# A change to a kernel

A Trainium2 kernel in raw Bass. Each change is traced through the code before it is run; then its result is given, and at the end why.

## The inputs

From the reference program:

~~~python
D_MODEL = 1024
BATCH = 1
SEQ = 512
DEPTH = 2
CHUNK = 64
HEAD_DIM = 64
D_MIX = D_MODEL
FOX_HEADS = 4
FOX_W = FOX_HEADS * HEAD_DIM
QUERY_BLOCK = 128
S5_CH = 256
S5_GROUP = 16
S5_GROUPS = S5_CH // S5_GROUP
S5_STATE = 64
S5_LAM_RE_MAX = -1e-4
RET_HEADS = 4
RET_W = RET_HEADS * HEAD_DIM
SWA_HEADS = 4
SWA_KV_HEADS = 2
SWA_Q_W = SWA_HEADS * HEAD_DIM
SWA_KV_W = SWA_KV_HEADS * HEAD_DIM
SWA_WINDOW = 128
SWA_WIN_CHUNKS = SWA_WINDOW // CHUNK
ROPE_THETA = 10000.0
D_FF = 2816
PLE_DIM = 256
RMS_EPS = 1e-6
IN_SPLITS = (FOX_W, FOX_W, FOX_W, FOX_HEADS, S5_CH, RET_W, RET_W, RET_W, RET_W, SWA_Q_W, SWA_KV_W, SWA_KV_W)
D_IN = 3 * FOX_W + FOX_HEADS + S5_CH + 4 * RET_W + SWA_Q_W + 2 * SWA_KV_W
kernel_name = "hybrid_parallel_heads_streaming_encoder"
~~~

The reference program's inputs, by name, type and shape:

~~~text
x: float32 [1, 512, 1024]
p: float32 [2, 1, 512, 256]
norm_ff1: float32 [2, 1024]
w1_ff1: float32 [2, 1024, 2816]
w3_ff1: float32 [2, 1024, 2816]
w2_ff1: float32 [2, 2816, 1024]
norm_mix: float32 [2, 1024]
w_in: float32 [2, 1024, 2564]
fox_b_f: float32 [2, 4]
fox_q_gain: float32 [2, 64]
fox_k_gain: float32 [2, 64]
s5_lam_re: float32 [2, 16, 64]
s5_lam_im: float32 [2, 16, 64]
s5_log_dt: float32 [2, 16]
s5_b_re: float32 [2, 16, 64, 16]
s5_b_im: float32 [2, 16, 64, 16]
s5_c_re: float32 [2, 16, 16, 64]
s5_c_im: float32 [2, 16, 16, 64]
s5_d: float32 [2, 256]
s5_w_glu: float32 [2, 256, 256]
s5_b_glu: float32 [2, 256]
swa_q_gain: float32 [2, 64]
swa_k_gain: float32 [2, 64]
swa_sinks: float32 [2, 4]
w_out: float32 [2, 1024, 1024]
norm_ff2: float32 [2, 1024]
w1_ff2: float32 [2, 1024, 2816]
w3_ff2: float32 [2, 1024, 2816]
w2_ff2: float32 [2, 2816, 1024]
norm_ple: float32 [2, 1024]
w_ple_gate: float32 [2, 1024, 1024]
w_ple_proj: float32 [2, 256, 1024]
~~~

## The kernel

This version passes the check below. Parts that the changes do not touch are left out, as marked.

~~~python
from contextlib import ExitStack
import math
import numpy as np
import concourse.bass as bass
from concourse import mybir
F32 = mybir.dt.float32
F32R = mybir.dt.float32r
I32 = mybir.dt.int32
ALU = mybir.AluOpType
ACT = mybir.ActivationFunctionType
AXX = mybir.AxisListType.X
P = 128
DEPTH = 2
# ... lines 14 to 16 left out
KD = D // P
NF = FF // P
HD = 64
NB = T // P
EPS = 1e-6
NEG = -1.0e30
SLOTS = 4
RAWS = 2
W2_CUTS = ((0, 8), (8, 15), (15, 22))
U_FFA, U_FFB, U_IN, U_OUT, U_PLE = 2 * NF, 3 * KD, 20, KD, 12
BASE = {}
_n = 0
for _name, _units in (("ffa0", U_FFA), ("ffb0", U_FFB), ("in", U_IN), ("out", U_OUT),
                      ("ffa1", U_FFA), ("ffb1", U_FFB), ("ple", U_PLE)):
    BASE[_name] = _n
# ... lines 32 to 35 left out
Z_ORDER = ["su0", "su1", "fq0", "fq1", "fk0", "fk1", "aq0", "aq1", "ak0", "fv0", "rq0", "fv1", "rq1",
           "av0", "rk0", "rv0", "rk1", "rv1", "rg0", "rg1"]
Z_KEEP = ["su0", "su1", "fq0", "fq1", "fk0", "fk1", "aq0", "aq1", "ak0", "rq0", "rq1", "rk0", "rk1",
          "rg0", "rg1"]
# ... lines 40 to 53 stand in the diff
DT, RR, SIN, COS, LRE, RED, TH, N0, LBR, LBI, Q0, Q1, Q2, KR, KI = range(15)
MAGIC = 1.5 * 2.0 ** 23
TWO_PI = (6.28125, 0.0019350051879882812, 2.0 * math.pi - 6.28125 - 0.0019350051879882812)
# ... lines 57 to 63 stand in the diff
    _n += _w
NPAR = _n
class Signal:
    def __init__(self, sem, per_layer, before=0, by=1):
        self.sem, self.per, self.before, self.by, self.count = sem, per_layer, before, by, 0
    def inc(self, times=1):
        self.count += times
        return self.sem, self.by
    def at(self, layer, k):
        return self.sem, layer * (self.per * self.by) + (self.before + k) * self.by
def unit_tiles(u):
    for f in range(2):
        if BASE[f"ffb{f}"] <= u < BASE[f"ffb{f}"] + U_FFB:
            lo, hi = W2_CUTS[(u - BASE[f"ffb{f}"]) % 3]
            return hi - lo
    return 4 if u >= BASE["ple"] + KD else 8
def fox_cols(i):
    return P * i * (i + 1) // 2
# ... lines 82 to 99 stand in the diff
        if name in NORMED:
            later.append(("zsq", name))
        if name == "ak0":
            later += [("rows",)] + [("scale", x) for x in NORMED] + [("swap", x) for x in ROPED[:3]]
        if name in ROPED[3:]:
            later.append(("swap", name))
        if n % 2 == 1 and n // 2 < NS5:
            if n // 2 + 1 < NS5:
# ... lines 108 to 126 stand in the diff
        self.last, self.closed, self.bank, self.before, self.number, self.turn = [None] * 8, [0] * 8, {}, {}, {}, 0
    def claim(self, key, bank, closes=True):
        assert key not in self.bank, key
        self.bank[key], self.before[key] = bank, self.last[bank]
        self.last[bank] = key
        if closes:
            self.closed[bank] += 1
            self.number[key] = self.closed[bank]
    def rotate(self, key, closes=True):
        self.claim(key, self.turn % 3, closes)
        self.turn += 1
def plan_banks():
# ... lines 139 to 146 left out
    for st in mixer_order():
        kind = st[0]
        if kind == "z":
            b.rotate(st, closes=False)
        elif kind in ("vturn", "flogit", "scale", "swap"):
# ... lines 152 to 154 left out
        elif kind == "zsq" and st[1] == NORMED[0]:
            b.claim(("rows",), 3, closes=False)
        elif kind == "s5in":
            b.claim(("s5re", st[1]), 4)
# ... lines 159 to 164 stand in the diff
        elif kind == "scores":
            for i in range(NB):
                b.claim(("scores", st[1], i), i)
        elif kind == "turn" and JOBS[st[1]][0] != "ret":
            for i in range(NB):
                b.claim(("turn", st[1], i), 4 + i % 2, closes=False)
# ... lines 171 to 179 stand in the diff
    for dt in range(KD):
        b.claim(("gate", dt), 4 + dt % 2, closes=False)
        b.claim(("proj", dt), 6 + dt % 2, closes=(dt % 2 == 0))
    return b
def trunk_kernel(nc, x_t, p_t, w13, w2, w_in, w_out, w_gate, w_proj, w_f, params, s5_b, s5_c, s5_glu, rope,
                 decay, masks, squares, rows, decay_sel, out):
    banks = plan_banks()
    order = mixer_order()
    with ExitStack() as ctx:
        at = [16512]
# ... lines 190 to 198 left out
        ROW = 4 * T
# ... lines 200 to 207 left out
        ssq = sb("ssq", [P, T])
        sq = sb("sq", [P, 2, T])
        sqr = sb("sqr", [P, 4, P])
        ident, ones, swap, head_ones = (sqr[:, i, :] for i in range(4))
        par_all = sb("par_all", [P, DEPTH, NPAR])
        par = sb("par", [P, NPAR])
# ... lines 214 to 225 left out
        dec = place("dec", [P, 4, T], m_off)
# ... lines 227 to 233 left out
        yh = place("yh", [P, KD, T], o, F32R)
        yl = place("yl", [P, KD, T], o + KD * ROW, F32R)
# ... lines 236 to 242 left out
        s5c = place("s5c", [P, 3, NS5, 32], o2 + ROW)
# ... lines 244 to 262 left out
        fsum = place("fsum", [68, T], o)
# ... lines 264 to 271 left out
        turned = [place(f"turned{i}", [P, NB, T], x_off + 80 * P + i * 4 * ROW) for i in range(2)]
        mask_t = place("mask_t", [P, T + 2 * P], x_off + 80 * P + 8 * ROW)
# ... lines 274 to 281 stand in the diff
        apart_pool = ctx.enter_context(nc.semaphore("apart_pool"))
        def signal(name, per_layer, before=0, by=1):
            signals.append(Signal(ctx.enter_context(nc.semaphore(name)), per_layer, before, by))
            return signals[-1]
        raw_full = [signal(f"raw_full{i}", UNITS // RAWS, by=16) for i in range(RAWS)]
        w_split_hi = signal("w_split_hi", UNITS)
        w_ready = signal("w_ready", UNITS, before=RAWS)
# ... lines 289 to 301 stand in the diff
        tup_ready = signal("tup_ready", 2 * NF)
        silu_ready = signal("silu_ready", 2 * NF)
# ... lines 304 to 308 left out
        dec_in = signal("dec_in", 1, by=16)
# ... lines 310 to 328 left out
        s5_used = signal("s5_used", NS5)
# ... lines 330 to 343 left out
        yrsq_ready = signal("yrsq_ready", 2)
        yroot_ready = signal("yroot_ready", 2)
        rgs_ready = signal("rgs_ready", 2)
        yn_ready = signal("yn_ready", 2)
        yh_ready = signal("yh_ready", KD)
        y_ready = signal("y_ready", KD)
# ... lines 350 to 356 left out
        reader = {("norm", nm): (root_ready, i + 1) for i, nm in enumerate(("ff0", "mix", "ff1", "ple"))}
# ... lines 358 to 365 left out
        for i in range(2):
            reader[("s5y", i)] = (yd_ready, i + 1)
            reader[("glu", i)] = (sig_ready, i + 1)
            reader[("rstat", i)] = (yroot_ready, i + 1)
        for i in range(NB):
# ... lines 371 to 377 stand in the diff
            reader[("proj", i)] = (pm_ready, i + 1)
        for f in range(2):
# ... lines 380 to 422 left out
        def _(pool):
            pool.sem_inc(w_ready.sem, RAWS)
            def split_unit(L, first, i, per, j, tiles, times=1):
                raw, hi, lo = w_raw[j % RAWS], w_hi[j % SLOTS], w_lo[j % SLOTS]
# ... lines 427 to 429 left out
            def feed_forward(L, f):
# ... lines 431 to 433 left out
                with pool.Fori(0, 2) as i:
                    for j in range(12):
                        lo, hi = W2_CUTS[j % 3]
                        split_unit(L, BASE[f"ffb{f}"], i, 12, j, hi - lo, 2)
            def phases(L, s):
                if s == 0:
                    pool.wait_ge(*s5_par.at(L, 2))
                if s >= 2:
                    pool.wait_ge(*s5_used.at(L, s - 1))
                for table, dst in ((ph_sin, s5sin), (ph_cos, s5cos)):
                    nc.gpsimd.tensor_tensor(
                        dst[:, s % 2, :].bitcast(I32).rearrange("p (c j) -> p c j", c=8),
                        table[:, :, s].unsqueeze(1).broadcast_to([P, 8, 64]),
                        ph_chunk[:, :, s].unsqueeze(2).broadcast_to([P, 8, 64]),
                        ALU.add).then_inc(*phase_ready.inc())
            with pool.Fori(0, DEPTH) as L:
                feed_forward(L, 0)
# ... lines 451 to 459 stand in the diff
                for j in range(U_PLE):
# ... lines 461 to 467 stand in the diff
                if banks.before[key]:
                    sig, k = reader[banks.before[key]]
                    pe.wait_ge(*sig.at(L, k))
# ... lines 471 to 493 stand in the diff
                    for j in range(4):
                        key = ("ffa", f, j)
# ... lines 496 to 517 left out
            def scores(L, n):
# ... lines 519 to 580 left out
            def mixers(L):
                for st in order:
# ... lines 583 to 630 left out
                    elif kind == "vturn":
# ... lines 632 to 634 left out
                        for b in range(NB):
                            mm = nc.tensor.transpose(ps[:, P * b:P * b + P], v_tmp[:, P * b:P * b + P], ident)
                        close(mm, st)
                    elif kind == "zsq":
# ... lines 639 to 642 left out
                        mm = nc.tensor.matmul(psum[3][0:14, :], head_sum[t], sq[:, t % 2, :], start=(t == 0),
# ... lines 644 to 650 left out
                    elif kind == "swap":
                        ps = open_bank(L, st)
                        if st[1] in NORMED:
                            pe.wait_ge(*scaled_ready.at(L, NORMED.index(st[1]) + 1))
                        else:
                            pe.wait_ge(*z_ready.at(L, Z_ORDER.index(st[1]) + 1))
                        close(nc.tensor.matmul(ps[:], swap, z[st[1]][:], start=True, stop=True), st)
                    elif kind == "scores":
                        n = st[1]
                        if n == 0:
# ... lines 661 to 687 stand in the diff
                    unit(L, BASE["ple"] + dt, dt, ps[:], xh, xl, 0, KD, True, True, x_done(L, 3) if dt == 0 else None)
                    if dt == 0:
                        norm(L, "ple", 3)
                pe.wait_ge(*p_ready.at(L, 1))
                for q in range(4):
                    pe.wait_ge(*w_ready.at(L, BASE["ple"] + KD + q + 1))
                    for e in range(2):
                        key = ("proj", 2 * q + e)
                        ps = open_bank(L, key)
                        for k in range(2):
                            for n, (w, x) in enumerate(((w_hi, ph), (w_hi, pl), (w_lo, ph))):
                                mm = nc.tensor.matmul(ps[:], w[q % SLOTS][:, 2 * e + k, :], x[:, k, :],
                                                      start=(k == 0 and n == 0), stop=(k == 1 and n == 2))
                        if e:
                            mm.then_inc(*unit_done.inc())
                        else:
                            close(mm, key)
        @block.scalar
        def _(act):
# ... lines 707 to 729 stand in the diff
                act.wait_ge(*unit_done.at(L, u + i * per + 1 - SLOTS))
                nc.scalar.activation(w_hi[u % SLOTS][:, 0:tiles, :], w_raw[u % RAWS][:, 0:tiles, :], ACT.Copy)\
                    .then_inc(*w_split_hi.inc(times))
            def root(L, name):
                ps = full(L, ("norm", name))
                nc.scalar.activation(rstd[:], ps[:], ACT.Sqrt, bias=EPS, scale=1.0 / D).then_inc(*root_ready.inc())
# ... lines 736 to 753 left out
            def y_high(L, i, src):
                nc.scalar.activation(yh[:, Y_TILE[i], :], src, ACT.Copy).then_inc(*yh_ready.inc())
            def mixers(L):
                act.wait_ge(*unit_done.at(L, BASE["in"]))
# ... lines 758 to 764 left out
                n_y = 0
                for st in order:
                    kind = st[0]
                    if kind == "z":
# ... lines 769 to 775 stand in the diff
                        act.wait_ge(*s5_par.at(L, 2))
# ... lines 777 to 783 stand in the diff
                        after(nc.scalar.activation(f, fsum[:], ACT.Abs))
                        after(nc.scalar.activation(f, f, ACT.Exp, scale=-1.0))
                        nc.scalar.activation(f, f, ACT.Ln, bias=1.0).then_inc(*fln_ready.inc())
# ... lines 787 to 792 left out
                    elif kind == "zsq":
                        t = NORMED.index(st[1])
                        act.wait_ge(*z_ready.at(L, Z_ORDER.index(st[1]) + 1))
# ... lines 796 to 810 left out
                    elif kind == "scores":
                        n = st[1]
                        if n == 0:
# ... lines 814 to 821 stand in the diff
                        if JOBS[n][0] == "swa":
                            nc.scalar.activation(st_m[:, 16:20], st_m[:, 4:8], ACT.Exp,
                                                 bias=par[:, PAR["sinks"]][:, hd:hd + 1])
                        for i in range(NB):
                            c0, w = (fox_cols(i), P * (i + 1)) if JOBS[n][0] == "fox" else \
                                (swa_cols(i), P * min(i + 1, 2))
                            ins = nc.scalar.activation(prob[m % 2][:, c0:c0 + w], prob[m % 2][:, c0:c0 + w], ACT.Exp,
                                                       bias=st_m[:, 4 + i:5 + i], accum_out=st_m[:, 8 + i:9 + i])
                        ins.then_inc(*exp_ready.inc())
                    elif kind == "turn" and JOBS[st[1]][0] != "ret":
# ... lines 832 to 835 left out
                        for i in range(NB):
                            act.wait_ge(*turn_done.at(L, NB * m + i + 1))
                            blocks = i + 1 if JOBS[n][0] == "fox" else min(i + 1, 2)
                            first = 0 if JOBS[n][0] == "fox" else 2 - blocks
                            nc.scalar.activation(turned[n % 2][:, first:first + blocks, P * i:P * i + P],
                                                 psum[4 + i % 2][:, 0:P * blocks].rearrange("p (b c) -> p b c", c=P),
                                                 ACT.Copy).then_inc(*turned_ready.inc())
# ... lines 843 to 847 left out
                    elif kind == "glu":
                        for m in range(2):
# ... lines 850 to 855 stand in the diff
                            n_y += 1
                        act.wait_ge(*y_ready.at(L, 2))
                        act.dma_start(dec[:], decay).then_inc(*dec_in.inc())
                    elif kind == "yout":
# ... lines 860 to 907 stand in the diff
                root(L, "ple")
                for k in range(KD):
# ... lines 910 to 917 stand in the diff
            half_turn = 1.0 / (2.0 * math.pi)
            def after(ins):
                ins.then_inc(*dve_step.inc())
                dve.wait_ge(*dve_step.at(layer, dve_step.count))
            def apart():
                dve.sem_inc(apart_dve, 1)
# ... lines 924 to 942 stand in the diff
                dve.wait_ge(*rstd_ready.at(L, n))
            def feed_forward(L, f):
                invert(L, 2 * f + 1)
                apart()
                with dve.Fori(0, NF // 2) as i:
                    for a in range(2):
                        k = NF * f + i * 2 + a + 1
                        dve.wait_ge(*unit_done.at(L, BASE[f"ffa{f}"] + i * 4 + 2 * a + 1))
                        V.tensor_tensor(t_gate[:, a, :], psum[2 * a][:], rstd[:], ALU.mult)\
                            .then_inc(*tgate_ready.inc(NF // 2))
                        dve.wait_ge(*unit_done.at(L, BASE[f"ffa{f}"] + i * 4 + 2 * a + 2))
# ... lines 954 to 964 left out
            def add_and_prepare(L, n, name, gain, per, scale):
                for k in range(KD):
                    dve.wait_ge(*unit_done.at(L, BASE[name] + per * (k + 1)))
                    ps = psum[4 + k % 4 if per == 3 else k % 4]
# ... lines 969 to 975 stand in the diff
                V.tensor_tensor(yl[:, k, :], src, yh[:, k, :].bitcast(F32), ALU.subtract).then_inc(*y_ready.inc())
# ... lines 977 to 1101 left out
            def mixers(L):
                n_y = 0
# ... lines 1104 to 1116 stand in the diff
                            evacuate(L, Z_ORDER.index(st[1]))
                    elif kind == "flogit":
                        ps = full(L, st)
# ... lines 1120 to 1125 stand in the diff
                        V.tensor_tensor_scan(fsum[:], ones[0:68, 0:1].broadcast_to([68, T]), fsum[:], 0.0, ALU.mult,
                                             ALU.add).then_inc(*f_ready.inc())
                    elif kind == "s5in":
                        s5_tile(L, st[1])
                    elif kind == "rows":
                        dve.wait_ge(*rroot_ready.at(L, 1))
                        V.reciprocal(r14, r14).then_inc(*r14_ready.inc())
# ... lines 1133 to 1137 left out
                    elif kind == "swap":
# ... lines 1139 to 1146 left out
                        V.tensor_tensor(zt[:], zt[:], y_rope[:, i % 2, :], ALU.add).then_inc(*roped_ready.inc())
                    elif kind == "scores":
# ... lines 1149 to 1152 left out
                        if n == RETS[0]:
                            dve.wait_ge(*dec_in.at(L, 1))
                        dve.wait_ge(*out_ready.at(L, n - 1))
                        for i in range(NB):
                            ps = full(L, ("scores", n, i))
# ... lines 1158 to 1164 stand in the diff
                            dve.wait_ge(*s5_used.at(L, 4 * yt + 4))
                            V.scalar_tensor_tensor(out=s5t[:, yt, :], in0=z[f"su{yt}"][:],
                                                   scalar=par[:, PAR["d"]][:, yt:yt + 1], in1=psum[6 + yt][:],
                                                   op0=ALU.mult, op1=ALU.add).then_inc(*yd_ready.inc())
                    elif kind == "glu":
                        for m in range(2):
# ... lines 1171 to 1192 stand in the diff
                if name in V_ORDER:
                    dst = v_tmp
                    if V_ORDER.index(name):
                        dve.wait_ge(*v_ready.at(L, V_ORDER.index(name)))
                else:
                    dst = z[name]
# ... lines 1199 to 1212 stand in the diff
                add_and_prepare(L, 1, "out", par[:, PAR["g_ff2"]], 1, 1.0)
                feed_forward(L, 1)
# ... lines 1215 to 1218 left out
                for k in range(KD):
                    dve.wait_ge(*unit_done.at(L, BASE["ple"] + k + 1))
# ... lines 1221 to 1224 left out
                for k in range(KD):
                    dve.wait_ge(*sg_ready.at(L, k + 1))
                    if k % 2:
                        dve.wait_ge(*unit_done.at(L, BASE["ple"] + KD + k // 2 + 1))
                        ps = psum[banks.bank[("proj", k)]]
                    else:
                        ps = full(L, ("proj", k))
# ... lines 1232 to 1239 stand in the diff
    wrong = {s.sem.name: (s.per, s.count) for s in signals if s.per and s.per != s.count}
    assert not wrong, wrong
CHECK_COUNTS = True
_CONSTANTS = {}
def _consts():
# ... lines 1245 to 1257 left out
    decay = np.stack([np.where(lag >= 0, g ** np.maximum(lag, 0), 0.0) * HD ** -0.5 for g in gamma],
# ... lines 1259 to 1273 left out
def kernel(**inputs):
# ... lines 1275 to 1306 left out
    def tiles(v):
        return v.reshape(-1, P).T
    for i in range(DEPTH):
        def put(name, v):
            params[:, i, PAR[name]] = v
# ... lines 1312 to 1318 stand in the diff
        bf = np.zeros((P, 1), np.float32)
        bf[0:4, 0] = bf[64:68, 0] = a["fox_b_f"][i]
# ... lines 1321 to 1335 left out
    squares, rope, decay, masks, rows, sel = _consts()
    data = dict(
        x_t=a["x"][0].T.reshape(KD, P, T).transpose(1, 0, 2),
# ... lines 1339 to 1354 left out
~~~

## The check

Each version is built for the chip and then run in the instruction-level simulator with its race detector on. The run must end, and the outputs must be finite and agree with the reference within bounds. A version can fail by a data race, a semaphore race, a deadlock, NaN or inf, wrong values, a read of memory that it has not written, or a refusal by the build. The simulator fills memory that was never written with NaN and refuses most reads of bytes that still belong to an earlier tile.

## Change 1, to the kernel above

~~~diff
--- before.py
+++ after.py
@@ -40,14 +40,16 @@
 V_ORDER = ["fv0", "fv1", "av0", "rv0", "rv1"]
 NORMED = ["fq0", "fq1", "fk0", "fk1", "aq0", "aq1", "ak0"]
 ROPED = ["aq0", "aq1", "ak0", "rq0", "rq1", "rk0", "rk1"]
-JOBS = [("fox", 0), ("fox", 1), ("fox", 2), ("fox", 3), ("ret", 0), ("ret", 1), ("ret", 2), ("ret", 3),
+JOBS = [("fox", 0), ("fox", 1), ("ret", 0), ("ret", 1), ("ret", 2), ("ret", 3), ("fox", 2), ("fox", 3),
         ("swa", 0), ("swa", 2), ("swa", 1), ("swa", 3)]
-Y_ORDER = ["glu0", "glu1", 0, 1, "ret0", "ret1", 4, 5]
-Y_TILE = [2, 3, 0, 1, 4, 5, 6, 7]
 SOFT = [n for n, job in enumerate(JOBS) if job[0] != "ret"]
 RETS = [n for n, job in enumerate(JOBS) if job[0] == "ret"]
+RET_PAIRS = [n // 2 for n in RETS[::2]]
+Y_ORDER = ["s5_0", "s5_1", 0, 1, 3, 2, 4, 5]
+Y_TILE = [2, 3, 0, 4, 1, 5, 6, 7]
 NS5 = 8
 CONSTS = 2
+EARLY_UNITS, EARLY_Y = 2, 7
 DVE_STEPS = 97
 ACT_STEPS = 2
 V_COL = {"fv0": 0, "fv1": 1, "av0": 2, "rv0": 3, "rv1": 4}
@@ -57,7 +59,7 @@
 TURN = float(np.nextafter(np.float32(2.0 * math.pi / 2.0 ** 32), np.float32(0)))
 PAR = {}
 _n = 0
-for _name, _w in (("g_mix", 8), ("g_ff2", 8), ("g_ple", 8), ("g_next", 8), ("fq", 1), ("fk", 1), ("aq", 1),
+for _name, _w in (("g_mix", 8), ("g_ff2", 8), ("g_ple", 8), ("g_ff1", 8), ("fq", 1), ("fk", 1), ("aq", 1),
                   ("ak", 1), ("sinks", 4), ("bf", 1), ("lre", 8), ("lim", 8), ("ldt", 8), ("d", 2),
                   ("bglu", 2)):
     PAR[_name] = slice(_n, _n + _w)
@@ -82,18 +84,22 @@
 def swa_cols(b):
     return 0 if b == 0 else P + 2 * P * (b - 1)
 def mixer_order():
-    steps = [("z", "su0"), ("norm",), ("z", "su1"), ("s5par",), ("z", "fq0"), ("s5in", 0), ("flogit",)]
+    steps = [("z", "su0"), ("norm",), ("z", "su1"), ("s5angles",), ("z", "fq0"), ("flogit",), ("s5c",), ("s5in", 0)]
     later = []
     turned_next = None
     rest = Z_ORDER[2:]
     for n, name in enumerate(rest):
         if n:
             steps.append(("z", name))
+        if n == 1:
+            steps.append(("fln",))
+        if n == 2:
+            steps.append(("fsum",))
         if turned_next:
             steps.append(("vturn", turned_next))
             turned_next = None
         for _ in range(2):
-            if later:
+            if later and n > 2:
                 steps.append(later.pop(0))
         if name in V_ORDER:
             turned_next = name
@@ -108,19 +114,31 @@
                 steps.append(("s5in", n // 2 + 1))
             steps.append(("s5out", n // 2))
     steps += later
-    steps += [("scores", 0), ("yd",)]
-    for n in range(len(JOBS)):
-        if n + 1 < len(JOBS):
+    steps += [("scores", 0), ("exp", 0), ("yd",)]
+    last = len(JOBS) - 1
+    for n in range(last + 1):
+        steps.append(("scale_prob", n))
+        if n < last:
             steps.append(("scores", n + 1))
         if n == 1:
             steps.append(("glu",))
-        steps += [("turn", n)]
-        if n % 2 == 0 and n:
-            steps.append(("yout", n // 2 - 1))
-        steps.append(("out", n))
-        if n == 9:
-            steps.append(("rstat",))
-    steps.append(("yout", len(JOBS) // 2 - 1))
+        if n > 2 and n % 2:
+            steps.append(("yout", (n - 3) // 2))
+        if n == last:
+            steps.append(("wout", 0))
+        steps.append(("turn", n))
+        if n < last:
+            steps.append(("exp", n + 1))
+        if n:
+            steps.append(("out", n - 1))
+        if n == 1:
+            steps.append(("glu_out",))
+        for t, m in enumerate(RET_PAIRS):
+            if n == 2 * m + 4:
+                steps.append(("rstat", t))
+            if n == 2 * m + 5:
+                steps.append(("rout", t))
+    steps += [("out", last)] + [("wout", dt) for dt in range(1, EARLY_UNITS)] + [("yout", last // 2)]
     return steps
 class Banks:
     def __init__(self):
@@ -159,6 +177,8 @@
             b.claim(("s5im", st[1]), 5)
         elif kind == "s5out" and st[1] % 4 == 0:
             b.claim(("s5y", st[1] // 4), 6 + st[1] // 4, closes=False)
+        elif kind == "wout":
+            b.claim(st, st[1] % 4, closes=False)
         elif kind == "glu":
             b.claim(("glu", 0), 4)
             b.claim(("glu", 1), 5)
@@ -171,9 +191,8 @@
         elif kind == "out" and st[1] % 2 == 0:
             b.claim(("y", st[1] // 2), 6 + st[1] // 2 % 2, closes=False)
         elif kind == "rstat":
-            b.claim(("rstat", 0), 4)
-            b.claim(("rstat", 1), 5)
-    for dt in range(KD):
+            b.claim(st, 4 + st[1])
+    for dt in range(EARLY_UNITS, KD):
         b.claim(("wout", dt), dt % 4, closes=False)
     feed_forward(1)
     b.claim(("norm", "ple"), 3)
@@ -274,8 +293,8 @@
         sel_f = place("sel_f", [68, 4, P], x_off + 80 * P + 8 * ROW + 4 * (T + 2 * P))
         assert 80 * P + 8 * ROW + 4 * (T + 2 * P) + 16 * P <= 2 * KD * ROW
         y_rope = sq
-        y_ret = [z["fq0"], z["fq1"]]
-        y_inv = [z["fk0"], z["fk1"]]
+        y_ret = [z["rq0"], z["rq1"]]
+        y_inv = [z["rk0"], z["rk1"]]
         psum = [ctx.enter_context(nc.psum_tensor(f"psum{i}", [P, T], F32)) for i in range(8)]
         signals = []
         apart_dve = ctx.enter_context(nc.semaphore("apart_dve"))
@@ -289,13 +308,13 @@
         unit_done = signal("unit_done", UNITS, before=SLOTS)
         bank_full = [signal(f"bank_full{i}", banks.closed[i]) for i in range(8)]
         const_in = signal("const_in", 0, by=16)
-        x_in = signal("x_in", 0, by=16)
+        x_in = [ctx.enter_context(nc.semaphore(f"x_in{k}")) for k in range(KD)]
         par_ready = signal("par_ready", 1)
-        h_ready = signal("h_ready", 4 * KD, before=4)
-        xh_ready = signal("xh_ready", 4 * KD, before=KD)
-        sq_ready = signal("sq_ready", 4 * KD, before=KD)
-        x_ready = signal("x_ready", 4 * KD, before=KD)
-        ssq_ready = signal("ssq_ready", 4 * KD, before=KD)
+        h_ready = signal("h_ready", 4 * KD, before=KD)
+        xh_ready = signal("xh_ready", 4 * KD)
+        sq_ready = signal("sq_ready", 4 * KD)
+        x_ready = signal("x_ready", 4 * KD)
+        ssq_ready = signal("ssq_ready", 4 * KD, before=2)
         root_ready = signal("root_ready", 4)
         rstd_ready = signal("rstd_ready", 4)
         tgate_ready = signal("tgate_ready", 2 * NF)
@@ -371,7 +390,7 @@
             reader.update({("scores", n, i): (scores_read, n + 1) for n in range(len(JOBS))})
             reader.update({("turn", n, i): (turned_ready, NB * m + i + 1) for m, n in enumerate(SOFT)})
         for m in range(len(JOBS) // 2):
-            reader[("y", m)] = (yrsq_ready, m - 1) if JOBS[2 * m][0] == "ret" else (y_ready, Y_ORDER.index(m) + 1)
+            reader[("y", m)] = (yrsq_ready, RET_PAIRS.index(m) + 1) if m in RET_PAIRS else (y_ready, Y_ORDER.index(m) + 1)
         for i in range(KD):
             reader[("wout", i)] = (h_ready, KD + i + 1)
             reader[("gate", i)] = (tg_ready, i + 1)
@@ -451,9 +470,9 @@
                 for j in range(4):
                     split_unit(L, BASE["in"], 0, U_IN, j, 8)
                 for s in range(NS5):
-                    phases(L, s)
                     for j in (4 + 2 * s, 5 + 2 * s):
                         split_unit(L, BASE["in"], 0, U_IN, j, 8)
+                    phases(L, s)
                 for j in range(U_OUT):
                     split_unit(L, BASE["out"], 0, U_OUT, j, 8)
                 feed_forward(L, 1)
@@ -461,7 +480,7 @@
                     split_unit(L, BASE["ple"], 0, U_PLE, j, 8 if j < KD else 4)
         @block.tensor
         def _(pe):
-            pe.sem_inc(h_ready.sem, 4)
+            pe.sem_inc(h_ready.sem, KD)
             pe.sem_inc(unit_done.sem, SLOTS)
             pe.wait_ge(const_in.sem, 16 * CONSTS)
             def open_bank(L, key):
@@ -471,23 +490,26 @@
                 return psum[banks.bank[key]]
             def close(mm, key):
                 mm.then_inc(*bank_full[banks.bank[key]].inc())
-            def unit(L, u, j, out_ap, hi, lo, k0, tiles, first, last, ready=None, times=1):
+            def unit(L, u, j, out_ap, hi, lo, k0, tiles, first, last, ready=None, times=1,
+                     picks=None):
                 pe.wait_ge(*w_ready.at(L, u + 1))
                 wh, wl = w_hi[j % SLOTS], w_lo[j % SLOTS]
-                for t in range(tiles):
+                picks = range(tiles) if picks is None else picks
+                for t in picks:
                     if ready:
                         ready(k0 + t)
                     for n, (w, x) in enumerate(((wh, hi), (wh, lo), (wl, hi))):
                         mm = nc.tensor.matmul(out_ap, w[:, t, :], x[:, k0 + t, :],
-                                              start=(first and t == 0 and n == 0),
-                                              stop=(last and t == tiles - 1 and n == 2))
-                mm.then_inc(*unit_done.inc(times))
+                                              start=(first and t == picks[0] and n == 0),
+                                              stop=(last and t == picks[-1] and n == 2))
+                if times:
+                    mm.then_inc(*unit_done.inc(times))
             def norm(L, name, n):
                 ps = open_bank(L, ("norm", name))
-                pe.wait_ge(*ssq_ready.at(L, KD * (n - 1) + KD))
+                pe.wait_ge(*ssq_ready.at(L, KD * n + KD))
                 close(nc.tensor.matmul(ps[:], ones, ssq[:], start=True, stop=True), ("norm", name))
             def x_done(L, n):
-                return lambda k: pe.wait_ge(*x_ready.at(L, KD * (n - 1) + k + 1))
+                return lambda k: pe.wait_ge(*x_ready.at(L, KD * n + k + 1))
             def ff(L, f):
                 n = (0, 2)[f]
                 def four(i, first, times):
@@ -661,27 +683,34 @@
                             pe.wait_ge(*late_in.at(L, 2))
                             pe.wait_ge(*f_ready.at(L, 1))
                             pe.wait_ge(*scaled_ready.at(L, 7))
-                        if n == 4:
+                        if n == RETS[0]:
                             pe.wait_ge(*roped_ready.at(L, 7))
                         scores(L, n)
+                    elif kind == "wout":
+                        dt = st[1]
+                        ps = open_bank(L, st)
+                        unit(L, BASE["out"] + dt, dt, ps[:], yh, yl, 0, KD, True, False,
+                             lambda k: pe.wait_ge(*y_ready.at(L, Y_TILE.index(k) + 1)), times=0,
+                             picks=Y_TILE[:EARLY_Y])
                     elif kind == "turn":
                         turn(L, st[1])
                     elif kind == "out":
                         head_out(L, st[1])
                     elif kind == "rstat":
-                        for t in range(2):
-                            ps = open_bank(L, ("rstat", t))
-                            pe.wait_ge(*yrsq_ready.at(L, t + 1))
-                            close(nc.tensor.matmul(ps[:], head_ones, y_inv[t][:], start=True, stop=True),
-                                  ("rstat", t))
+                        t = st[1]
+                        ps = open_bank(L, st)
+                        pe.wait_ge(*yrsq_ready.at(L, t + 1))
+                        close(nc.tensor.matmul(ps[:], head_ones, y_inv[t][:], start=True, stop=True), st)
             with pe.Fori(0, DEPTH) as L:
                 ff(L, 0)
                 mixers(L)
                 for dt in range(KD):
-                    ps = open_bank(L, ("wout", dt))
+                    early = dt < EARLY_UNITS
+                    ps = psum[banks.bank[("wout", dt)]] if early else open_bank(L, ("wout", dt))
                     if dt == 0:
                         pe.wait_ge(*y_ready.at(L, KD))
-                    unit(L, BASE["out"] + dt, dt, ps[:], yh, yl, 0, KD, True, True)
+                    unit(L, BASE["out"] + dt, dt, ps[:], yh, yl, 0, KD, not early, True,
+                         picks=Y_TILE[EARLY_Y:] if early else None)
                 ff(L, 1)
                 for dt in range(KD):
                     ps = open_bank(L, ("gate", dt))
@@ -707,23 +736,25 @@
             act.dma_start(par_all[:], params).then_inc(*const_in.inc())
             act.dma_start(sqr[:], squares).then_inc(*const_in.inc())
             for k in range(KD):
-                act.dma_start(h[:, k, :], x_t[:, k, :]).then_inc(*x_in.inc())
+                act.dma_start(h[:, k, :], x_t[:, k, :]).then_inc(x_in[k], 16)
             def after(ins):
                 ins.then_inc(*act_step.inc())
                 act.wait_ge(*act_step.at(layer, act_step.count))
             def full(L, key):
                 act.wait_ge(*bank_full[banks.bank[key]].at(L, banks.number[key]))
                 return psum[banks.bank[key]]
-            def prepare(L, n, k, gain, start=False):
-                if not start:
-                    act.wait_ge(*h_ready.at(L, KD * n + k + 1))
-                i = KD * n + k
-                if not (start and k < 2):
-                    act.wait_ge(*ssq_ready.at(L, i - 1))
+            def round_x(L, n, k, gain):
+                if n == 0:
+                    act.wait_ge(x_in[k], 16)
+                act.wait_ge(*h_ready.at(L, KD * (n - 1) + k + 1))
                 nc.scalar.activation(xh[:, k, :], h[:, k, :], ACT.Copy, scale=gain[:, k:k + 1])\
-                    .then_inc(*xh_ready.inc(0 if start else 1))
-                nc.scalar.activation(sq[:, k % 2, :], h[:, k, :], ACT.Square)\
-                    .then_inc(*sq_ready.inc(0 if start else 1))
+                    .then_inc(*xh_ready.inc())
+            def square(L, n, k):
+                act.wait_ge(*ssq_ready.at(L, KD * n + k - 1))
+                nc.scalar.activation(sq[:, k % 2, :], h[:, k, :], ACT.Square).then_inc(*sq_ready.inc())
+            def prepare(L, n, k, gain):
+                round_x(L, n, k, gain)
+                square(L, n, k)
             def high(L, u, i=0, per=0, tiles=None, times=1):
                 tiles = unit_tiles(u) if tiles is None else tiles
                 act.wait_ge(*raw_full[u % RAWS].at(L, u // RAWS + i * (per // RAWS) + 1))
@@ -769,7 +800,7 @@
                         high(L, BASE["in"] + Z_ORDER.index(st[1]) + SLOTS)
                     elif kind == "norm":
                         root(L, "mix")
-                    elif kind == "s5par":
+                    elif kind == "s5angles":
                         nc.scalar.activation(tiny[:, DT, :], par[:, PAR["ldt"]], ACT.Exp).then_inc(*s5_act.inc())
                         act.wait_ge(*s5_par.at(L, 1))
                         nc.scalar.activation(tiny[:, RR, :], tiny[:, RED, :], ACT.Exp)
@@ -777,7 +808,7 @@
                         nc.scalar.activation(tiny[:, SIN, :], tiny_i[:, 0, :], ACT.Sin, scale=TURN)
                         nc.scalar.activation(tiny[:, COS, :], tiny_i[:, 7, :], ACT.Sin, scale=TURN)\
                             .then_inc(*s5_act.inc())
-                    elif kind == "flogit":
+                    elif kind == "fln":
                         act.wait_ge(*flog_ready.at(L, 1))
                         act.wait_ge(*f_in.at(L, 1))
                         f = sq[0:68, 0, :]
@@ -814,8 +845,8 @@
                             act.wait_ge(*unit_done.at(L, BASE["out"]))
                             act.dma_start(mask_t[:], masks).then_inc(*late_in.inc())
                             act.dma_start(sel_f[:], decay_sel).then_inc(*late_in.inc())
-                        if JOBS[n][0] == "ret":
-                            continue
+                    elif kind == "exp" and JOBS[st[1]][0] != "ret":
+                        n = st[1]
                         m, hd = SOFT.index(n), JOBS[n][1]
                         st_m = stats[:, m % 2, :]
                         act.wait_ge(*max_ready.at(L, m + 1))
@@ -850,6 +881,9 @@
                             ps = full(L, ("glu", m))
                             nc.scalar.activation(s5u[:, m, :], ps[:], ACT.Sigmoid,
                                                  bias=par[:, PAR["bglu"]][:, m:m + 1]).then_inc(*sig_ready.inc())
+                        for t in range(2):
+                            nc.scalar.activation(z[f"rg{t}"][:], z[f"rg{t}"][:], ACT.Silu).then_inc(*rgs_ready.inc())
+                    elif kind == "glu_out":
                         for m in range(2):
                             act.wait_ge(*y5_ready.at(L, m + 1))
                             y_high(L, n_y, s5t[:, m, :])
@@ -860,48 +894,47 @@
                         m = st[1]
                         act.wait_ge(*out_ready.at(L, 2 * m + 2))
                         ps = psum[6 + m % 2]
-                        if JOBS[2 * m][0] == "ret":
-                            nc.scalar.activation(y_ret[m - 2][:], ps[:], ACT.Copy)
-                            nc.scalar.activation(y_inv[m - 2][:], ps[:], ACT.Square).then_inc(*yrsq_ready.inc())
-                            nc.scalar.activation(z[f"rg{m - 2}"][:], z[f"rg{m - 2}"][:], ACT.Silu)\
-                                .then_inc(*rgs_ready.inc())
+                        if m in RET_PAIRS:
+                            t = RET_PAIRS.index(m)
+                            nc.scalar.activation(y_ret[t][:], ps[:], ACT.Copy)
+                            nc.scalar.activation(y_inv[t][:], ps[:], ACT.Square).then_inc(*yrsq_ready.inc())
                         else:
                             y_high(L, n_y, ps[:])
                             n_y += 1
                     elif kind == "rstat":
-                        for t in range(2):
-                            ps = full(L, ("rstat", t))
-                            nc.scalar.activation(y_inv[t][:], ps[:], ACT.Sqrt, bias=EPS, scale=1.0 / HD)\
-                                .then_inc(*yroot_ready.inc())
-                        for t in range(2):
-                            act.wait_ge(*yn_ready.at(L, t + 1))
-                            y_high(L, n_y, y_ret[t][:])
-                            n_y += 1
-            act.wait_ge(const_in.sem, 16 * CONSTS)
-            for k in range(KD):
-                act.wait_ge(x_in.sem, 16 * KD)
-                prepare(0, -1, k, par_all[:, 1, PAR["g_next"]], start=True)
+                        ps = full(L, st)
+                        nc.scalar.activation(y_inv[st[1]][:], ps[:], ACT.Sqrt, bias=EPS, scale=1.0 / HD)\
+                            .then_inc(*yroot_ready.inc())
+                    elif kind == "rout":
+                        act.wait_ge(*yn_ready.at(L, st[1] + 1))
+                        y_high(L, n_y, y_ret[st[1]][:])
+                        n_y += 1
             with act.Fori(0, DEPTH) as layer:
                 L = layer
+                high(L, 0)
                 act.wait_ge(*par_ready.at(L, 1))
-                for u in range(SLOTS):
-                    high(L, u)
+                for k in range(KD):
+                    round_x(L, 0, k, par[:, PAR["g_ff1"]])
+                    if k % 2 and k // 2 + 1 < SLOTS:
+                        high(L, k // 2 + 1)
+                for k in range(KD):
+                    square(L, 0, k)
                 feed_forward(L, 0)
                 for k in range(KD):
                     for u in range(3):
                         high(L, BASE["ffb0"] + 3 * k + u + SLOTS)
-                    prepare(L, 0, k, par[:, PAR["g_mix"]])
+                    prepare(L, 1, k, par[:, PAR["g_mix"]])
                 mixers(L)
                 for k in range(KD):
                     high(L, BASE["out"] + k + SLOTS)
-                    prepare(L, 1, k, par[:, PAR["g_ff2"]])
+                    prepare(L, 2, k, par[:, PAR["g_ff2"]])
                 act.dma_start(p_raw[:].rearrange("p a t -> p (a t)").rearrange("p (o n) -> p o n", o=1),
                               p_t[:, bass.ds(L, 1), :]).then_inc(*p_in.inc())
                 feed_forward(L, 1)
                 for k in range(KD):
                     for u in range(3):
                         high(L, BASE["ffb1"] + 3 * k + u + SLOTS)
-                    prepare(L, 2, k, par[:, PAR["g_ple"]])
+                    prepare(L, 3, k, par[:, PAR["g_ple"]])
                 act.wait_ge(*p_in.at(L, 1))
                 act.wait_ge(*unit_done.at(L, BASE["ple"]))
                 nc.scalar.activation(ph[:], p_raw[:], ACT.Copy).then_inc(*ph_ready.inc())
@@ -910,8 +943,6 @@
                     act.wait_ge(*tg_ready.at(L, k + 1))
                     nc.scalar.activation(gate[:, k, :], t_gate[:, k % 2, :], ACT.Sigmoid).then_inc(*sg_ready.inc())
                     high(L, BASE["ple"] + k + SLOTS)
-                for k in range(KD):
-                    prepare(L, 3, k, par[:, PAR["g_next"]])
         @block.vector
         def _(dve):
             V = nc.vector
@@ -924,19 +955,22 @@
             def full(L, key):
                 dve.wait_ge(*bank_full[banks.bank[key]].at(L, banks.number[key]))
                 return psum[banks.bank[key]]
-            def prepare(L, n, k, gain, start=False):
-                i = KD * n + k + 1
-                dve.wait_ge(*xh_ready.at(L, i))
+            def rest_of_x(L, n, k, gain):
+                dve.wait_ge(*xh_ready.at(L, KD * n + k + 1))
                 V.scalar_tensor_tensor(out=xl[:, k, :], in0=h[:, k, :], scalar=gain[:, k:k + 1],
                                        in1=xh[:, k, :].bitcast(F32), op0=ALU.mult, op1=ALU.subtract)\
-                    .then_inc(*x_ready.inc(0 if start else 1))
+                    .then_inc(*x_ready.inc())
+            def add_square(L, n, k):
+                i = KD * n + k + 1
                 dve.wait_ge(*sq_ready.at(L, i))
                 if k == 0:
-                    V.tensor_copy(ssq[:], sq[:, 0, :]).then_inc(*ssq_ready.inc(0 if start else 1))
+                    V.tensor_copy(ssq[:], sq[:, 0, :]).then_inc(*ssq_ready.inc())
                 else:
                     dve.wait_ge(*ssq_ready.at(L, i - 1))
-                    V.tensor_tensor(ssq[:], ssq[:], sq[:, k % 2, :], ALU.add)\
-                        .then_inc(*ssq_ready.inc(0 if start else 1))
+                    V.tensor_tensor(ssq[:], ssq[:], sq[:, k % 2, :], ALU.add).then_inc(*ssq_ready.inc())
+            def prepare(L, n, k, gain):
+                rest_of_x(L, n, k, gain)
+                add_square(L, n, k)
             def invert(L, n):
                 dve.wait_ge(*root_ready.at(L, n))
                 V.reciprocal(rstd[:], rstd[:]).then_inc(*rstd_ready.inc())
@@ -969,7 +1003,7 @@
                     V.scalar_tensor_tensor(out=h[:, k, :], in0=ps[:], scalar=scale, in1=h[:, k, :], op0=ALU.mult,
                                            op1=ALU.add).then_inc(*h_ready.inc())
                     dve.wait_ge(*h_ready.at(L, KD * n + k + 1))
-                    prepare(L, n, k, gain)
+                    prepare(L, n + 1, k, gain)
             def y_low(L, i, src):
                 dve.wait_ge(*yh_ready.at(L, i + 1))
                 k = Y_TILE[i]
@@ -1104,13 +1138,14 @@
                 for st in order:
                     kind = st[0]
                     if kind == "norm":
+                        invert(L, 2)
+                        evacuate(L, 0)
                         dve.wait_ge(*mix_in.at(L, 6))
                         V.tensor_tensor(wf[:], wf[:], par[:, PAR["g_mix"]].unsqueeze(2).broadcast_to([P, KD, 68]),
                                         ALU.mult).then_inc(*wf_ready.inc())
-                        invert(L, 2)
-                        evacuate(L, 0)
-                    elif kind == "s5par":
+                    elif kind == "s5angles":
                         s5_angles(L)
+                    elif kind == "s5c":
                         s5_matrices(L)
                     elif kind == "z":
                         if st[1] != Z_ORDER[0]:
@@ -1120,6 +1155,7 @@
                         V.tensor_tensor(fsum[:], ps[0:68, :], rstd[0:68, :], ALU.mult).then_inc(*flog_ready.inc())
                         dve.wait_ge(*flog_ready.at(L, 1))
                         V.tensor_scalar(fsum[:], fsum[:], par[0:68, PAR["bf"]], None, ALU.add).then_inc(*f_in.inc())
+                    elif kind == "fsum":
                         dve.wait_ge(*fln_ready.at(L, 1))
                         after(V.scalar_tensor_tensor(out=fsum[:], in0=fsum[:], scalar=0.0, in1=sq[0:68, 0, :],
                                                      op0=ALU.min, op1=ALU.subtract))
@@ -1158,7 +1194,7 @@
                             ins = V.tensor_tensor(turned[n % 2][:, i, P * i:T], ps[:, 0:T - P * i],
                                                   dec[:, JOBS[n][1], 0:T - P * i], ALU.mult)
                         ins.then_inc(*scores_read.inc())
-                    elif kind == "turn" and JOBS[st[1]][0] != "ret":
+                    elif kind == "scale_prob" and JOBS[st[1]][0] != "ret":
                         soft_scale(L, st[1])
                     elif kind == "yd":
                         for yt in range(2):
@@ -1171,22 +1207,23 @@
                             dve.wait_ge(*sig_ready.at(L, m + 1))
                             V.tensor_tensor(s5t[:, m, :], z[f"su{m}"][:], s5u[:, m, :], ALU.mult)\
                                 .then_inc(*y5_ready.inc())
+                    elif kind == "glu_out":
                         for m in range(2):
                             y_low(L, n_y, s5t[:, m, :])
                             n_y += 1
-                    elif kind == "yout" and JOBS[2 * st[1]][0] != "ret":
+                    elif kind == "yout" and st[1] not in RET_PAIRS:
                         y_low(L, n_y, psum[6 + st[1] % 2][:])
                         n_y += 1
                     elif kind == "rstat":
-                        for t in range(2):
-                            dve.wait_ge(*yroot_ready.at(L, t + 1))
-                            V.reciprocal(y_inv[t][:], y_inv[t][:])
-                            dve.wait_ge(*rgs_ready.at(L, t + 1))
-                            after(V.tensor_tensor(y_ret[t][:], y_ret[t][:], z[f"rg{t}"][:], ALU.mult))
-                            V.tensor_tensor(y_ret[t][:], y_ret[t][:], y_inv[t][:], ALU.mult).then_inc(*yn_ready.inc())
-                        for t in range(2):
-                            y_low(L, n_y, y_ret[t][:])
-                            n_y += 1
+                        t = st[1]
+                        dve.wait_ge(*yroot_ready.at(L, t + 1))
+                        V.reciprocal(y_inv[t][:], y_inv[t][:])
+                        dve.wait_ge(*rgs_ready.at(L, t + 1))
+                        after(V.tensor_tensor(y_ret[t][:], y_ret[t][:], z[f"rg{t}"][:], ALU.mult))
+                        V.tensor_tensor(y_ret[t][:], y_ret[t][:], y_inv[t][:], ALU.mult).then_inc(*yn_ready.inc())
+                    elif kind == "rout":
+                        y_low(L, n_y, y_ret[st[1]][:])
+                        n_y += 1
             def evacuate(L, j):
                 name = Z_ORDER[j]
                 dve.wait_ge(*unit_done.at(L, BASE["in"] + j + 1))
@@ -1199,14 +1236,17 @@
                 V.tensor_tensor(dst[:], psum[banks.bank[("z", name)]][:], rstd[:], ALU.mult).then_inc(*z_ready.inc())
             layer = 0
             dve.wait_ge(const_in.sem, 16 * CONSTS)
-            for k in range(KD):
-                prepare(0, -1, k, par_all[:, 1, PAR["g_next"]], start=True)
+            dve.sem_inc(ssq_ready.sem, 2)
             with dve.Fori(0, DEPTH) as layer:
                 L = layer
                 dve.wait_ge(*ssq_ready.at(L, 0))
                 V.tensor_copy(par[:].rearrange("p (o n) -> p o n", o=1), par_all[:, bass.ds(L, 1), :])\
                     .then_inc(*par_ready.inc())
                 dve.wait_ge(*par_ready.at(L, 1))
+                for k in range(KD):
+                    rest_of_x(L, 0, k, par[:, PAR["g_ff1"]])
+                for k in range(KD):
+                    add_square(L, 0, k)
                 feed_forward(L, 0)
                 add_and_prepare(L, 0, "ffb0", par[:, PAR["g_mix"]], 3, 0.5)
                 mixers(L)
@@ -1232,8 +1272,6 @@
                     V.tensor_tensor(t_up[:, k % 2, :], ps[:], gate[:, k, :], ALU.mult).then_inc(*pm_ready.inc())
                     dve.wait_ge(*pm_ready.at(L, k + 1))
                     V.tensor_tensor(h[:, k, :], h[:, k, :], t_up[:, k % 2, :], ALU.add).then_inc(*h_ready.inc())
-                    dve.wait_ge(*h_ready.at(L, 3 * KD + k + 1))
-                    prepare(L, 3, k, par[:, PAR["g_next"]])
         if CHECK_COUNTS:
             check_counts(signals)
 def check_counts(signals):
@@ -1312,7 +1350,7 @@
         put("g_mix", tiles(a["norm_mix"][i]))
         put("g_ff2", tiles(a["norm_ff2"][i]))
         put("g_ple", tiles(a["norm_ple"][i]))
-        put("g_next", tiles(a["norm_ff1"][(i + 1) % DEPTH]))
+        put("g_ff1", tiles(a["norm_ff1"][i]))
         for name, key in (("fq", "fox_q_gain"), ("fk", "fox_k_gain"), ("aq", "swa_q_gain"), ("ak", "swa_k_gain")):
             put(name, np.tile(a[key][i], 2)[:, None])
         put("sinks", np.broadcast_to(a["swa_sinks"][i][None, :], (P, 4)))
~~~

### Trace

1. Hunks in the diff's order.
   - JOBS moves the four "ret" jobs to positions 2 to 5; `Y_ORDER` and `Y_TILE` are rewritten; `RET_PAIRS`, `EARLY_UNITS`, `EARLY_Y` are new.
   - `g_next` becomes `g_ff1`, same width.
   - `mixer_order` splits s5par into s5angles/s5c and flogit into flogit/fln/fsum. It adds exp, scale_prob, glu_out, wout, per-t rstat and rout.
   - Bank claims: wout 0 and 1 move into the mixers (banks 0, 1); rstat t on bank 4+t.
   - `y_ret`/`y_inv` move from fq/fk to rq/rk.
   - `x_in` becomes eight semaphores; the `before` values of h_ready, xh_ready, sq_ready, x_ready and ssq_ready change.
   - `reader[("y", m)]` uses `RET_PAIRS`; Pool's `phases` moves after its two splits.
   - PE: `unit` gets `picks` and `times=0`; norm and x_done indices shift by KD; wout is split.
   - ACT: prepare becomes round_x and square; the mixer branches are split; the start of the layer is reordered.
   - DVE: the same splits; `ssq_ready` is pre-incremented by 2; the tail prepare is removed.

2. Does the layer-start bookkeeping add up? ACT's `round_x` with n=0 waits `h_ready.at(L, KD * (n - 1) + k + 1)`, which is 32L+8-8+k+1 = 32L+k+1. In layer 0 that is 1 to 8, met by `pe.sem_inc(h_ready.sem, KD)`. In layer 1 it is 33 to 40; layer 0 gives 8+32 = 40, and 32+k+1 is the h update of proj k. The totals agree.

3. `square` with n=0 waits 32L+2+k-1: values 1, 2, 3 for k=0, 1, 2. The first two come from `dve.sem_inc(ssq_ready.sem, 2)`; the third needs the add of k=0, which frees sq slot 0. DVE's top wait `ssq_ready.at(L, 0)` is 2 in layer 0 and 34 in layer 1, all 32 adds of layer 0, so `par` is overwritten after its last gains were read. Units 0 to 3 get their `high` at the start and at k=1, 3, 5; k=7 gives 4, which fails `< SLOTS`. This part is sound.

4. Removed ACT waits: `const_in` and the shared `x_in`. ACT now reads gains only from `par`, behind `par_ready`, and DVE still waits `const_in` before copying it. Each h tile is guarded by `act.wait_ge(x_in[k], 16)`; DVE's reads of h come behind `xh_ready`. PE's norm of ff0 waits 32L+2+8, after the eighth add.

5. Pool: the splits of units 4+2s and 5+2s now precede `phases(L, s)`. For s=1 these are units 6 and 7, whose `high` runs at z fq0 and fq1, before `("s5in", 1)`. For s=7, units 18 and 19 follow z indices 14 and 15, at n=12 and 13, and `("s5in", 7)` is appended at n=13. No cycle arises there.

6. With s5c now between flogit and fsum, does an S5 scratch overlay `fsum` or `sq`? The body of `s5_matrices` and most placements are left out, so nothing is inferred. zsq, which also writes `sq`, is popped only for n > 2, after fsum at n=2.

7. Job order by hand: SOFT = [0, 1, 6, 7, 8, 9, 10, 11], RETS = [2, 3, 4, 5], RET_PAIRS = [1, 2]. Outputs emerge as S5 0, S5 1, pair 0 (n=3), pair 1 by rout 0 (n=7), pair 3 (n=9), pair 2 by rout 1 (n=9), pair 4 (n=11), pair 5. That equals `Y_ORDER`; `Y_TILE` puts them at 2, 3, 0, 4, 1, 5, 6, 7. The y banks alternate 6 and 7 with readers yrsq 1 and 2 for pairs 1 and 2. The numbering is consistent.

8. `y_ret` on rq and `y_inv` on rk: yout 1 waits `out_ready.at(L, 4)`, after PE has read rq0 and rk0 for jobs 2 and 3. Fox heads 2 and 3, now later, keep fq1 and fk1. That move is needed and closes.

9. Do the moved ret jobs get their decay table in time? Steps generated for n=0: scale_prob 0, scores 1, turn 0, exp 1. For n=1: scale_prob 1, `("scores", 2)`, `("glu",)`, turn 1, exp 2, out 0, `("glu_out",)`. Job 2 is ("ret", 0).

10. DVE at `("scores", 2)`: `if n == RETS[0]:` holds, since RETS[0] is now 2, and `dve.wait_ge(*dec_in.at(L, 1))` waits for 16 in layer 0. The only printed increment is ACT's `act.dma_start(dec[:], decay).then_inc(*dec_in.inc())`. Could a left-out line supply another? `dec_in` is declared with one per layer, and `check_counts` asserts `s.per == s.count`, so there is exactly one.

11. Where does that DMA stand? The diff inserts `elif kind == "glu_out":` above `for m in range(2): act.wait_ge(*y5_ready.at(L, m + 1))`, so the y5 waits, `act.wait_ge(*y_ready.at(L, 2))` and the DMA all belong to glu_out. In ACT's program the DMA thus follows waits on y5_ready 1 and 2 and on y_ready 2.

12. Who raises those? `y5_ready` comes from DVE's `V.tensor_tensor(s5t[:, m, :], z[f"su{m}"][:], s5u[:, m, :], ALU.mult)` in `("glu",)`, and `y_ready` from `y_low` in `("glu_out",)`. Both stand after `("scores", 2)` in DVE's instruction stream. A sequencer blocked in a wait issues nothing after it; the Trainium skill gives each engine one instruction stream with its own program counter, synchronised only through semaphores.

13. The cycle: DVE at scores 2 needs dec_in=16; ACT issues that DMA only after y5_ready and y_ready=2; DVE raises those only after scores 2. Could a preset value break it? `dec_in` has before=0, and y_ready is declared with no `before`. In the old order RETS[0] was 4 and scores 4 was generated at n=3, after glu at n=1, so the wait could be met. Moving the ret jobs two places earlier put it ahead of its own producer.

14. Remaining places: wout 0 stands at n=11 after yout 4, and its largest y wait is `y_ready` 7, raised by that yout; wout 1 follows out 11. `picks` then leaves tile 7 for the closing pass with `first` false. These lie beyond the stop.

15. Weighing: the cycle of step 13 lies in layer 0, in program order, on every schedule and any timing. The hidden overlays of step 6 are only possible faults, and no race shows in the printed lines before scores 2. The forecast is a hang, with DVE waiting on dec_in and ACT on y5_ready in layer 0.

Verdict before the run: it deadlocks (chance of passing: 3 in 100).

### Result

The version deadlocked.

~~~text
DeadlockException: Deadlock detected!
simulate(): machine quiescent with 40 timeline(s) still parked — deadlock:
  core 0 I-1189: parked on SemWait { wait: SyncWait { sync_type: semaphore, id: 104, ant_name: Some("w_split_hi"), wait_mode: sem_ge_reg, wait_value: None, wait_reg: Some("Pool_tmp_1186") }, receive_overhead_ns: 35 }
  core 0 I-2991: parked on SemWait { wait: SyncWait { sync_type: semaphore, id: 149, ant_name: Some("scores_read"), wait_mode: sem_ge_reg, wait_value: None, wait_reg: Some("PE_tmp_2988") }, receive_overhead_ns: 29 }
  core 0 I-5225: parked on SemWait { wait: SyncWait { sync_type: semaphore, id: 164, ant_name: Some("y5_ready"), wait_mode: sem_ge_reg, wait_value: None, wait_reg: Some("Activation_tmp_4942") }, receive_overhead_ns: 8 }
[cut]
~~~

## Trying a fix

Steps 9 to 13 found it. The Activation wait on y5_ready is ACT's end of that cycle; PE's on scores_read likely follows from DVE stopping at scores 2, before its increment, and Pool's on w_split_hi from ACT stopping. The rest of the list is cut.

~~~diff
--- before.py
+++ after.py
@@ -121,5 +121,5 @@
         if n < last:
             steps.append(("scores", n + 1))
-        if n == 1:
+        if n == 0:
             steps.append(("glu",))
         if n > 2 and n % 2:
@@ -132,5 +132,5 @@
         if n:
             steps.append(("out", n - 1))
-        if n == 1:
+        if n == 0:
             steps.append(("glu_out",))
         for t, m in enumerate(RET_PAIRS):
~~~

Both S5 output steps now precede scores 2 in every stream, so y5_ready, y_ready 2 and the dec DMA no longer depend on it, and the DMA keeps its waits. Counts and Y_ORDER stay; bank claims follow the new order. The main risk was hidden by the stop: fsum and yh are both placed at a variable named o, perhaps with one value, and yout 0 now precedes fox scores 6 and 7. Chance of passing: 57 in 100.

The patched version passed the check.

The pass confirms that `dec_in` is now raised without anything that DVE does after its wait; the patched version was not run on a chip. The patch cures the fault: `y_ready` 2 still precedes the DMA. It gives up part of the old placement: DVE's scale_prob 1 and scores 2 now follow both S5 output steps. Neither hunk was run alone. The forecast's shared offset for `fsum` and `yh` was a guess at left-out lines; no such overlap showed.

## Why change 1 failed

The rule comes from the code: an engine's stream stops at a wait until the semaphore reaches the awaited value, so a producer must not depend on anything that the waiting engine does later.

In the kernel before the change the same DMA and wait were safe, because `RETS[0]` was 4 and scores 4 was generated at n=3, after glu at n=1.

A chip would hang too: the Trainium skill's overview gives each engine its own instruction stream, and its hang guide names an unsatisfiable set of semaphore waits as a cause.

The trace in hindsight. The forecast was right. Steps 10 to 13 decided it, and they hold. The patched version bears them out: it leaves the job order and the waits on `dec_in`, `y5_ready` and `y_ready` 2 as they were and moves only the two S5 output steps ahead of scores 2; PE's waits before it reuses a bank follow the new order of claims.

Step 8 overstates in "That move is needed": in PE order scores 7 (n=6) precedes out 5 (n=6), which brings `out_ready` to the 6 that yout 2 awaits, so the fox scores would have been issued before fq1 was overwritten. Which tiles `scores` reads is left out.

Step 6 rested on left-out S5 lines. The patched version, with the same fsum order, settles that doubt for the simulator.

To carry over. When jobs are reordered across several engine streams, find for each wait keyed to a job index, such as `RETS[0]`, the line or lines that raise it, and check that no wait at or ahead of such a line in its engine's stream depends, directly or through another engine, on something later in the waiting engine's stream.
